# A change to a kernel

A Trainium2 kernel in Tile. Each change is traced through the code before it is run; then its result is given, and at the end why.

## The inputs

From the reference program:

~~~python
D_MODEL = 1024
BATCH = 1
SEQ = 256
DEPTH = 2
D_MIX = D_MODEL
HEAD_DIM = 64
A_HEADS = 6
A_DIM = A_HEADS * HEAD_DIM
IDX_HEADS = 4
IDX_DIM = 64
TOPK_MAX = 256
Q_BLOCK = 128
B_HEADS = 6
B_DK = 64
B_DV = 64
B_DIM = B_HEADS * B_DV
HGRN_CHUNK = 64
C_GROUPS = 4
C_DIM = D_MIX - A_DIM - B_DIM
C_GROUP_DIM = C_DIM // C_GROUPS
C_CHUNK = 128
ROPE_THETA = 10000.0
F_DENSE = 2816
N_EXPERTS = 8
TOP_K = 2
F_EXPERT = 3584
N_DENSE = (DEPTH + 1) // 2
N_MOE = DEPTH // 2
EPS = 1e-6
IN_WIDTHS = (A_DIM, HEAD_DIM, HEAD_DIM, IDX_HEADS * IDX_DIM, IDX_DIM, IDX_HEADS, B_HEADS * B_DK, B_HEADS * B_DK, B_HEADS * B_DV, B_HEADS * B_DV, 2 * C_DIM)
IN_DIM = sum(IN_WIDTHS)
N_MEM = 256
SC_WIDTH = D_MODEL // 2
SC_GROUPS = 8
CONV_K = 3
POOL_WIDTH = D_MODEL // 2
POOL_WINDOWS = (2, 4, 8, 16)
POOL_GROUP = POOL_WIDTH // len(POOL_WINDOWS)
EVEN_IN = 3 * SC_WIDTH + POOL_WIDTH
EVEN_MIX = SC_WIDTH + POOL_WIDTH
ML_HEADS = 4
ML_HEAD_DIM = 128
ML_WIDTH = ML_HEADS * ML_HEAD_DIM
def setup_inputs(seed=0):
    out = dict(first_inputs(seed))
    for name, value in second_inputs(seed + 1).items():
        if name != "x":
            out[name + "_2"] = value
    return out
def setup_inputs(seed=0):
    import zlib
    import numpy as np
    out = dict(_drawn_inputs(seed))
    spreads = {}
    factors = {'hgrn_out_norm': 4.284,
     'gmlp_vnorm_g': 5.027,
     'gmlp_vnorm_b': 3.792,
     'gmlp_b_s': 6.053,
     'norm_xattn_g_2': 8.0,
     'mem_norm_g_2': 5.849,
     'od_q_norm_g_2': 8.0,
     'od_kv_norm_g_2': 8.0,
     'od_ml_norm_g_2': 3.313}
    for name, (base, spread) in spreads.items():
        noise = np.random.default_rng([zlib.crc32(name.encode()), seed]).standard_normal(out[name].shape)
        drawn = base * np.exp(spread * noise) if base else spread * noise
        out[name] = __import__('jax').numpy.asarray(drawn.astype(out[name].dtype))
    for name, factor in factors.items():
        out[name] = (out[name] * factor).astype(out[name].dtype)
    return out
~~~

## The kernel

This version passes the check below. Parts that the changes do not touch are left out, as marked.

~~~python
import math
from contextlib import ExitStack
import concourse.bass as bass
import concourse.tile as tile
from concourse import mybir
from concourse.masks import make_identity
F32 = mybir.dt.float32
F32R = mybir.dt.float32r
I32 = mybir.dt.int32
U32 = mybir.dt.uint32
AF = mybir.ActivationFunctionType
OP = mybir.AluOpType
AX = mybir.AxisListType
P = 128
D = 1024
T = 256
EPS = 1e-6
NEG = -1.0e38
REPL = -3.0e38
BIG = -1.0e30
class Body:
    def __init__(self, ctx, tc, a, out):
        self.ctx, self.tc, self.nc, self.a, self.out = ctx, tc, tc.nc, a, out
        self.n = 0
        self.dbg = {}
    def pool(self, name, bufs=1, psum=False, ctx=None):
        kw = dict(space=bass.MemoryType.PSUM) if psum else {}
        return (ctx or self.ctx).enter_context(self.tc.tile_pool(name=name, bufs=bufs, **kw))
    def t(self, pool, shape, tag, dtype=F32, bufs=None):
        self.n += 1
        kw = {} if bufs is None else dict(bufs=bufs)
        return pool.tile(list(shape), dtype, name=f"{tag}_{self.n}", tag=tag, **kw)
    def c(self, shape, tag, dtype=F32):
        return self.t(self.cst, shape, tag, dtype)
    def acc(self, n=512):
        return self.t(self.psA, [P, 512], "acc")[:, :n]
    def ps(self):
        return self.t(self.psT, [P, 512], "ps")
    def dump(self, name, xs):
        if name in self.dbg:
            for b in range(2):
                self.nc.sync.dma_start(self.dbg[name][:, b, :], xs[b])
    def raw_tile(self, W, kt0, nkt, n0, n):
        key = (W.tensor.name, W.offset, kt0, nkt, n0, n)
        if key in self.early:
            return self.early.pop(key)
        r = self.raw([P, nkt, n])
        self.nc.sync.dma_start(r, W[kt0 * P:(kt0 + nkt) * P, n0:n0 + n].rearrange("(k p) n -> p k n", p=P))
        return r
    def raw(self, shape, dtype=F32):
        pools = self.rawps
        self.nraw += 1
        return self.t(pools[self.nraw % len(pools)], shape, "raw", dtype)
    def fetch(self, W, kt0, nkt, n0, n):
        r = self.raw_tile(W, kt0, nkt, n0, n)
        self.early[(W.tensor.name, W.offset, kt0, nkt, n0, n)] = r
    def wsplit(self, r, nkt, n):
        nc = self.nc
        step = max(1, 1024 // n)
        parts = []
        for k0 in range(0, nkt, step):
            m = min(step, nkt - k0)
            wh = self.t(self.whp, [P, m, n], "wh", F32R)
            wl = self.t(self.wlp, [P, m, n], "wl", F32R)
            nc.scalar.activation(wh, r[:, k0:k0 + m, :], AF.Copy)
            nc.vector.tensor_tensor(wl, r[:, k0:k0 + m, :], wh.bitcast(F32), op=OP.subtract)
            parts.append((wh, wl))
        return lambda k: tuple(w[:, k % step, :] for w in parts[k // step])
    def wtile(self, W, kt0, nkt, n0, n):
        return self.wsplit(self.raw_tile(W, kt0, nkt, n0, n), nkt, n)
    def mm3(self, ac, hi, lo, wh, wl, first, last):
        nc = self.nc
        nc.tensor.matmul(ac, hi, wh, start=first, stop=False)
        nc.tensor.matmul(ac, hi, wl, start=False, stop=False)
        nc.tensor.matmul(ac, lo, wh, start=False, stop=last)
    def g_lin_a(self, acts, W, kts, n0, n, accs, done=None, kstep=None):
        kstep = kstep or max(1, min(kts, 2048 // n))
        for k0 in range(0, kts, kstep):
            nk = min(kstep, kts - k0)
            wt = self.wtile(W, k0, nk, n0, n)
            for i, ac in enumerate(accs):
                for k in range(nk):
                    self.mm3(ac, *acts(i, k0 + k), *wt(k), k0 + k == 0, k0 + k == kts - 1)
            yield
        if done:
            done(accs)
    def lin_a(self, *a, **k):
        for _ in self.g_lin_a(*a, **k):
            pass
    def g_lin_b(self, hh, hl, W, kts, n0, nft, cb):
        nc = self.nc
        per = max(1, min(2, 2048 // (kts * P)))
        for f0 in range(0, nft, per):
            nf = min(per, nft - f0)
            acc = self.acc()
            wt = self.wtile(W, 0, kts, n0 + f0 * P, nf * P)
            for f in range(nf):
                ac = acc[:, f * T:(f + 1) * T]
                for k in range(kts):
                    lh, ll = (w[:, f * P:(f + 1) * P] for w in wt(k))
                    nc.tensor.matmul(ac, lh, hh[:, k, :], start=k == 0, stop=False)
                    nc.tensor.matmul(ac, lh, hl[:, k, :], start=False, stop=False)
                    nc.tensor.matmul(ac, ll, hh[:, k, :], start=False, stop=k == kts - 1)
            for f in range(nf):
                cb(f0 + f, acc[:, f * T:(f + 1) * T])
            yield
    def lin_b(self, *a):
        for _ in self.g_lin_b(*a):
            pass
    def down(self, acts, W, kts, nb, done, tail=1, hook=None, order=None):
        accs = [[self.acc() for _ in range(2)] for _ in range(nb)]
        starts = list(order or range(0, kts, 2))
        begin, end = starts[0], starts[-1] + 1
        head, rest = starts[:-tail], starts[-tail:]
        def mms(b, k, w):
            hi, lo = acts(b, k)
            for h in range(2):
                sl = slice(h * 512, (h + 1) * 512)
                self.mm3(accs[b][h], hi, lo, w[0][:, sl], w[1][:, sl], k == begin, k == end)
        for k0 in head:
            wt = self.wtile(W, k0, 2, 0, D)
            for k in range(2):
                for b in range(nb):
                    mms(b, k0 + k, wt(k))
            if hook:
                hook(k0)
        wts = [(k0, self.wtile(W, k0, 2, 0, D)) for k0 in rest]
        for b in range(nb):
            for k0, wt in wts:
                for k in range(2):
                    mms(b, k0 + k, wt(k))
        for b in range(nb):
            done(b, accs[b])
    def weave(self, *gens):
        live = [(g, n) for g, n in gens]
        while live:
            for item in list(live):
                g, n = item
                for _ in range(n):
                    if next(g, self) is self:
                        live.remove(item)
                        break
    def transpose(self, out, in_, m):
        self.nc.tensor.transpose(out, in_, self.ident[:m, :m])
    def split(self, src, hi, lo):
        self.nc.scalar.activation(hi, src, AF.Copy)
        self.nc.vector.tensor_tensor(lo, src, hi.bitcast(F32), op=OP.subtract)
    def to_T(self, src, n, hi, lo):
        for g in range(0, n, 4):
            m = min(4, n - g)
            pt = self.ps()
            for q in range(m):
                self.transpose(pt[:, q * P:(q + 1) * P], src[:, (g + q) * P:(g + q + 1) * P], P)
            v = pt[:, :m * P].rearrange("p (a b) -> p a b", b=P)
            self.split(v, hi[:, g:g + m, :], lo[:, g:g + m, :])
    def rpow(self, ss, n, scale, pool, tag):
        nc = self.nc
        ms = self.t(pool, [P, n], tag + "_m", bufs=2)
        nc.gpsimd.tensor_scalar(ms, ss, scale, EPS, op0=OP.mult, op1=OP.add)
        r = self.t(pool, [P, n], tag + "_r", bufs=2)
        nc.gpsimd.tensor_tensor(r, ms, self.mhalf.to_broadcast([P, n]), op=OP.pow)
        return r
    def rstd(self, x, d):
        nc = self.nc
# ... lines 165 to 173 left out
        nc.gpsimd.tensor_tensor(r, ms, self.mhalf, op=OP.pow)
        return r
    def diag(self, rs):
        dg = self.t(self.sm, [P, P], "dg", bufs=2)
        self.nc.vector.tensor_scalar(dg, self.ident, rs, None, op0=OP.mult)
        return dg
    def norm_block(self, x, n, put, rs=None):
        nc = self.nc
        rs = self.rstd(x, n * P) if rs is None else rs
        dg = self.diag(rs)
        for g in range(0, n, 4):
            m = min(4, n - g)
            pt = self.ps()
            for q in range(m):
                nc.tensor.matmul(pt[:, q * P:(q + 1) * P], x[:, (g + q) * P:(g + q + 1) * P], dg, start=True, stop=True)
            put(g, pt[:, :m * P].rearrange("p (a b) -> p a b", b=P))
        return rs
    def norm_T(self, xs, gcol, shcol=None, full=None, n=8, pools=None, tags=("hTh", "hTl"), known=(None, None)):
        nc = self.nc
# ... lines 193 to 195 left out
        for b, x in enumerate(xs):
            def put(g, pv, b=b):
                m = pv.shape[1]
                t32 = None
                if shcol is not None and full is None:
                    t32 = self.t(self.sm, [P, 4, P], "junk", bufs=2)
                for q in range(m):
# ... lines 203 to 205 left out
                    if full is not None:
                        if k % 2:
                            nc.vector.tensor_scalar(full[:, k, tk], v, gc, shcol[:, k:k + 1], op0=OP.mult, op1=OP.add)
                        else:
                            nc.scalar.activation(full[:, k, tk], v, AF.Identity, scale=gc, bias=shcol[:, k:k + 1])
                    elif shcol is None:
                        nc.scalar.activation(hh[:, k, tk], v, AF.Copy, scale=gc)
                        nc.vector.scalar_tensor_tensor(hl[:, k, tk], v, gc, hh[:, k, tk].bitcast(F32), op0=OP.mult, op1=OP.subtract)
                    else:
                        nc.scalar.activation(t32[:, q, :], v, AF.Identity, scale=gc, bias=shcol[:, k:k + 1])
                if t32 is not None:
# ... lines 217 to 220 left out
        if full is not None:
            return rss
        return hh, hl
    def tok(self, hh, hl):
        return lambda i, kt: (hh[:, kt, i * P:(i + 1) * P], hl[:, kt, i * P:(i + 1) * P])
    def resid(self, b, accs, gb=None):
        nc = self.nc
        for h, acc in enumerate(accs):
            xs = self.x[b][:, h * 512:(h + 1) * 512]
            if gb is None:
                nc.vector.tensor_tensor(xs, xs, acc, op=OP.add)
            else:
                tmp = self.t(self.sm, [P, 512], "junk", bufs=2)
                nc.vector.tensor_tensor(tmp, acc, gb[:, h * 512:(h + 1) * 512], op=OP.mult)
                nc.vector.tensor_tensor(xs, xs, tmp, op=OP.add)
    def bcast(self, pool, ap1d, n, tag):
        r = self.t(pool, [P, n], tag)
        self.nc.sync.dma_start(r, ap1d.partition_broadcast(P))
        return r
    def columns(self, tag, items):
        nc = self.nc
        rows = sum(n for _, _, n in items)
        with ExitStack() as ctx:
            r = self.t(self.pool("rows" + tag, 1, ctx=ctx), [rows, P], "rows")
            o = 0
# ... lines 246 to 256 left out
    def setup(self):
# ... lines 258 to 261 left out
        self.rawps = [self.pool("raw", 4)] * 4
        self.whp = self.pool("wh", 4)
        self.wlp = self.pool("wl", 4)
        self.psA = self.pool("psA", 4, psum=True)
        self.psT = self.pool("psT", 4, psum=True)
        self.early, self.nraw, self.cols = {}, 0, {}
        self.rows = lambda ap, s: ap.rearrange(s, p=P)
        self.ident = self.c([P, P], "ident")
# ... lines 270 to 281 left out
    def load_x(self):
        self.x = []
        for b in range(2):
            x = self.t(self.io, [P, D], f"x{b}")
            self.nc.sync.dma_start(x, self.a["x"][0, b * P:(b + 1) * P, :])
            self.x.append(x)
    def constants_a(self):
        nc, a = self.nc, self.a
        rows = self.rows
        self.columns("colsA", [
            ("g_mix", rows(a["g_norm_mix"], "l (t p) -> (l t) p"), 16),
            ("g_ffn", rows(a["g_norm_ffn"], "l (t p) -> (l t) p"), 16),
            ("lb", rows(a["hgrn_lb_logits"], "l (t p) -> (l t) p"), 6),
            ("b_s", a["gmlp_b_s"].rearrange("l g t -> (l g) t"), 8),
        ])
    def tables(self):
        nc, a = self.nc, self.a
        tctx = ExitStack()
        self.tmp = self.pool("tmp", 1, ctx=tctx)
        inv = self.bcast(self.tmp, a["rope_inv"][0], 48, "inv")
        self.rope = {}
        for tag, key, o, h in (("A", "positions", 0, 32), ("B", "positions_2", 32, 16)):
            pi = self.t(self.tmp, [P, 2], "pi" + tag, I32)
            nc.scalar.dma_start(pi, a[key][0].rearrange("(b p) -> p b", p=P))
            pf = self.t(self.tmp, [P, 2], "pf" + tag)
            nc.vector.tensor_copy(pf, pi)
# ... lines 308 to 350 left out
        for _ in range(4):
# ... lines 352 to 360 left out
    def g_ada(self, l, j, out):
        nc, a = self.nc, self.a
        ap, bufs, abufs = self.adap
# ... lines 364 to 373 left out
        if j in (2, 5):
            for h in range(2):
# ... lines 376 to 378 left out
                nc.scalar.activation(out[:, sl], pt, AF.Copy)
        else:
            pt = self.ps()
            for q in range(8):
                nc.tensor.matmul(pt[:, q:q + 1], ac[:, q * P:(q + 1) * P], self.one, start=True, stop=True)
            nc.vector.tensor_copy(out, pt[:, :8])
    def g_ada_norm(self, l, j):
        nc = self.nc
        sh = self.c([P, 8], f"sh{l}{j}")
        sc = self.c([P, 8], f"sc{l}{j}")
        gs = self.c([P, 8], f"gs{l}{j}")
        yield from self.g_ada(l, j + 1, sc)
        g = self.cols["g_ffn" if j else "g_mix"][:, l * 8:l * 8 + 8]
        nc.vector.scalar_tensor_tensor(gs, sc, 1.0, g, op0=OP.add, op1=OP.mult)
        yield from self.g_ada(l, j, sh)
        self.mod[l, j] = (sh, gs)
    def g_ada_gate(self, l, j):
        gb = self.t(self.gates[j], [P, D], f"gb{j}")
        yield from self.g_ada(l, j, gb)
        self.mod[l, j] = gb
    def side_step(self):
        while self.side:
            if next(self.side[0], self) is not self:
                return
            self.side.pop(0)
    def side_flush(self):
        while self.side:
            self.side_step()
    def rope_apply(self, src, dst, cs, sn, nh, h, pool, tag):
        nc = self.nc
        b2 = lambda ap, w: ap[:, None, :].to_broadcast([P, nh, w])
        t2 = self.t(pool, [P, nh, 2 * h], tag)
        nc.vector.tensor_tensor(t2[:, :, :h], src[:, :, h:], b2(sn[:, :h], h), op=OP.mult)
        nc.vector.tensor_tensor(t2[:, :, h:], src[:, :, :h], b2(sn[:, h:], h), op=OP.mult)
        nc.vector.tensor_tensor(dst, src, b2(cs, 2 * h), op=OP.mult)
        nc.vector.tensor_tensor(dst, dst, t2, op=OP.add)
    def g_attend(self, pool, j, nh, dv, logits, scale, bias, v, tag, res, halves=1, pb=1):
        nc = self.nc
        nb = j + 1
        S = nb * P
# ... lines 419 to 438 left out
        def finish(grp, pT):
            for q, (h, s) in enumerate(grp):
                nc.tensor.matmul(o[:, h * dv:(h + 1) * dv], pT[:, q, :], v(h, s), start=s == 0, stop=s == nb - 1)
# ... lines 442 to 456 left out
    def scaled(self, pool, o, rs, nh, dv, tag, bufs=None):
        r = self.t(pool, [P, nh, dv], tag, bufs=bufs)
        self.nc.vector.tensor_tensor(r, o[:, :nh * dv].rearrange("p (h d) -> p h d", d=dv),
                                     rs[:, :, None].to_broadcast([P, nh, dv]), op=OP.mult)
        return r.rearrange("p h d -> p (h d)")
    def g_dsa(self, pool, st):
        nc = self.nc
# ... lines 464 to 499 left out
    def g_dsa_block(self, pool, j, st):
# ... lines 501 to 504 left out
        S = (j + 1) * P
        score = self.t(pool, [P, T], "dsc", bufs=2)
        pts = []
        for h in range(4):
# ... lines 509 to 513 left out
            if h == 0:
                nc.vector.tensor_scalar(score[:, :S], v, 0.0, iw[:, j, 0:1], op0=OP.max, op1=OP.mult)
            else:
                rl = self.t(pool, [P, T], "drl", bufs=2)
                nc.scalar.activation(rl[:, :S], v, AF.Relu)
# ... lines 519 to 534 left out
        def logits(h, ps, j=j, S=S):
            bp = 64 * (h % 2)
            nc.tensor.matmul(ps, qkT[bp:bp + 64, h // 2, j * P:(j + 1) * P], qkT[bp:bp + 64, 3, :S], start=True, stop=True)
# ... lines 538 to 545 left out
    def lbounds(self):
        nc = self.nc
        lb = self.cols["lb"]
        d = self.c([P, 6], "lbd")
        nc.vector.tensor_tensor(d[:, 0:3], lb[:, 3:6], lb[:, 0:3], op=OP.subtract)
        nc.vector.tensor_scalar(d[:, 3:6], d[:, 0:3], -1.0, None, op0=OP.mult)
        return self.logsig(d, [P, 6], self.cst, "lbls")
    def logsig(self, f, shape, pool, tag, etag=None):
        nc = self.nc
        e = self.t(pool, shape, etag or tag + "e", bufs=3 if etag else None)
        nc.scalar.activation(e, f, AF.Abs)
        nc.scalar.activation(e, e, AF.Exp, scale=-1.0)
        nc.scalar.activation(e, e, AF.Ln, bias=self.one[:shape[0]])
        o = self.t(pool, shape, tag + "o")
        nc.vector.scalar_tensor_tensor(o, f, 0.0, e, op0=OP.min, op1=OP.subtract)
        return o
    def g_hgrn(self, pool, l, st):
        nc = self.nc
# ... lines 564 to 569 left out
        LB = self.t(pool, shp, "hLB")
# ... lines 571 to 573 left out
        else:
            b3 = lambda ap: ap[:, :, None].to_broadcast(shp)
            lbc = self.lbounds()
            A, C = b3(lbc[:, 0:3]), b3(lbc[:, 3:6])
# ... lines 578 to 592 left out
        B = self.t(pool, shp, "hf")
# ... lines 594 to 599 left out
        at = self.t(pool, [P, 12, 64], "hat")
        def products(src_s, src_t, job, level=0):
            for q in range(2):
                pt = self.ps()
                rw = slice(64 * q, 64 * q + 64)
                for c in range(6):
                    b, f = c // 3, c % 3
                    for u in range(1 if level == 6 else 2):
                        s0 = b * P + 64 * u
                        t0 = s0 + 64 if level == 6 else s0
                        nc.tensor.matmul(pt[64 * u:64 * u + 64, c * 64:(c + 1) * 64], src_s[rw, f, s0:s0 + 64], src_t[rw, f, t0:t0 + 64], start=True, stop=True)
                job(q * 6, pt[:, :384].rearrange("p (a b) -> p a b", b=64))
        def factors(j):
            L = 1 << j
            v = lambda ap: ap.rearrange("p f (n w) -> p (f n) w", w=2 * L)
            M = self.t(pool, shp, "hM", bufs=3)
            mid = v(B)[:, :, L - 1:L].to_broadcast([P, 3 * T // (2 * L), L])
            nc.vector.tensor_tensor(v(M)[:, :, :L], v(LB)[:, :, :L], mid, op=OP.add)
            if j < 7:
                nc.vector.tensor_tensor(v(M)[:, :, L:], v(B)[:, :, L:], mid, op=OP.subtract)
                nc.scalar.activation(fl(M), fl(M), AF.Exp)
            else:
                nc.scalar.activation(v(M)[:, :, :L], v(M)[:, :, :L], AF.Exp)
                nc.scalar.activation(v(M)[:, :, L:], v(B)[:, :, L:], AF.Exp)
            nc.vector.tensor_tensor(v(M)[:, :, L:], v(M)[:, :, L:], v(qT)[:, :, L:], op=OP.mult)
            return M
        while not st.get("fq"):
            yield
        idb = self.id64[:, None, :].to_broadcast([P, 6, 64])
        M = factors(0)
# ... lines 630 to 632 left out
        for j in range(8):
            cur = M
            if j < 7:
                M = factors(j + 1)
# ... lines 637 to 639 left out
            elif j == 6:
                x2 = self.t(pool, [P, 12, 64], "hLB")
                products(cur, cur, lambda c0, pv: nc.scalar.activation(x2[:64, c0:c0 + 6, :], pv[:64], AF.Copy), 6)
                nc.scalar.activation(x2[64:, :, :], at[64:, :, :], AF.Copy)
            else:
                a01 = self.t(pool, [P, 6, P], "hlso")
                for q in range(2):
# ... lines 647 to 669 left out
    def headnorm(self, pool, o, nh, d, tag, sqtag, otag, bufs=2):
        nc = self.nc
        sq = self.t(pool, [P, nh * d], sqtag, bufs=bufs)
        nc.scalar.activation(sq, o[:, :nh * d], AF.Square)
        ss = self.t(pool, [P, nh], tag + "ss", bufs=2)
        nc.vector.tensor_reduce(ss, sq.rearrange("p (h d) -> p h d", d=d), AX.X, OP.add)
        rs = self.rpow(ss, nh, 1.0 / d, pool, tag)
        return self.scaled(pool, o, rs, nh, d, otag, bufs)
    def g_gmlp(self, pool, l, st):
        nc, a = self.nc, self.a
# ... lines 680 to 720 left out
    def mixer_a(self, l, side):
        nc, a = self.nc, self.a
        sh1, gs1 = self.mod[l, 0]
        W = a["w_in"][l]
        hh, hl = self.norm_T(self.x, gs1, sh1)
        with ExitStack() as ctx:
            pool = self.pool(f"mixA{l}", 1, ctx=ctx)
            acts = self.tok(hh, hl)
# ... lines 729 to 760 left out
            def sides():
                for g in side:
                    yield from g
            with ExitStack() as dctx:
                dp = self.pool(f"dsa{l}", 1, ctx=dctx)
                gp = self.pool(f"gmlp{l}", 1, ctx=dctx)
                self.weave((stream(), 1), (self.g_dsa(dp, st), 3), (self.g_dsa_block(dp, 1, st), 2), (self.g_dsa_block(dp, 0, st), 2), (self.g_hgrn(pool, l, st), 1), (self.g_gmlp(gp, l, st), 1), (sides(), 1))
            g1 = self.mod[l, 2]
            self.down(self.tok(st["mh"], st["ml"]), a["w_out"][l], 8, 2, lambda b, ac: self.resid(b, ac, g1), order=(6, 0, 2, 4))
    def ffn(self, hh, hl, Wg, g0, Wu, u0, F, Wd, done):
        nc = self.nc
        with ExitStack() as ctx:
            pool = self.pool(f"ffn{self.n}", 1, ctx=ctx)
            acts = self.tok(hh, hl)
            aT = []
            pend = None
            def turn(s, th, tl, m):
                for b in range(2):
                    self.to_T(s[b], m, th[:, :, b * P:(b + 1) * P], tl[:, :, b * P:(b + 1) * P])
            for f0 in range(0, F, 512):
                n = min(512, F - f0)
                m = n // P
                ag = [self.acc(n) for _ in range(2)]
                for _ in self.g_lin_a(acts, Wg, 8, g0 + f0, n, ag, kstep=4):
                    self.side_step()
                if pend:
# ... lines 787 to 790 left out
                au = [self.acc(n) for _ in range(2)]
                for _ in self.g_lin_a(acts, Wu, 8, u0 + f0, n, au, kstep=4):
                    self.side_step()
                th = self.t(pool, [P, m, T], "fth", F32R, bufs=6)
# ... lines 795 to 799 left out
            def fa(i, kt):
                th, tl = aT[kt // 4]
                return th[:, kt % 4, i * P:(i + 1) * P], tl[:, kt % 4, i * P:(i + 1) * P]
            def hook(k0):
                if k0 == 0:
                    turn(*pend)
                self.side_step()
            self.down(fa, Wd, F // P, 2, done, hook=hook)
    def ffn_a(self):
        a = self.a
        sh, gs = self.mod[0, 3]
        hh, hl = self.norm_T(self.x, gs, sh)
        self.side = [self.g_ada_gate(0, 5), self.g_ada_norm(1, 0), self.g_ada_gate(1, 2), self.g_ada_norm(1, 3)]
        def done(b, ac):
            self.side_flush()
            self.resid(b, ac, self.mod[0, 5])
        self.ffn(hh, hl, a["ffn_w_gate"][0], 0, a["ffn_w_up"][0], 0, 2816, a["ffn_w_down"][0], done)
    def moe(self):
        nc, a = self.nc, self.a
        sh, gs = self.mod[1, 3]
        self.ovf = self.t(self.cst, [1, 1], "ovf", I32)
        self.rt = self.t(self.cst, [P, 2, 24], "route")
        mctx = ExitStack()
        more = self.pool("raw2", 4, ctx=mctx)
        pool = self.pool("moe", 1, ctx=mctx)
        if self.second:
            kv = self.mem_kv(1, (more, more), pool, ("raw", "raw"), ("y0", "y1"))
            next(kv)
        else:
            kv = iter(())
        self.setup_b()
        with ExitStack() as fctx:
            self.moe_start(pool, self.pool("raw3", 4, ctx=fctx), kv, sh, gs)
        self.rawps = self.rawps + [more] * 4
        self.ethp = self.pool("eth", 1, ctx=mctx)
        self.y = [self.t(pool, [P, D], f"y{b}") for b in range(2)]
        tail = None
        for e in range(8):
            if e == 4:
                for W in (a["moe_w_gate"][0, e], a["moe_w_up"][0, e]):
                    for k0 in (0, 4):
                        self.fetch(W, k0, 4, 0, 512)
                if tail:
                    tail()
                    tail = None
                self.overflow(pool, sh, gs)
                for _ in self.g_prep(pool, e, sh, gs):
                    pass
            tail = self.expert(pool, e, sh, gs, tail)
        g2 = self.mod[1, 5]
        if self.ends:
            gfin = self.bcast(pool, a["g_final"], D, "xg32")
        for b in range(2):
            nc.vector.tensor_tensor(self.y[b], self.y[b], g2, op=OP.mult)
            nc.vector.tensor_tensor(self.x[b], self.x[b], self.y[b], op=OP.add)
        tail()
        if self.ends:
            self.first_end(gfin)
        self.rawps = self.rawps[:4]
        mctx.close()
    def moe_start(self, pool, first, kv, sh, gs):
        a = self.a
        rawps, self.rawps = self.rawps, [first]
        for W in (a["moe_w_gate"][0, 0], a["moe_w_up"][0, 0]):
            for k0 in (0, 4):
                self.fetch(W, k0, 4, 0, 512)
        self.rawps = rawps
        def main():
            yield from self.g_route(sh, gs)
            yield from self.g_prep(pool, 0, sh, gs)
        self.weave((main(), 1), (kv, 1))
        xg = self.prepped[1]
        acts = lambda i, k: (xg[:, 0, k, :], xg[:, 1, k, :])
        self.first = [self.acc(), self.acc()]
        self.lin_a(acts, a["moe_w_gate"][0, 0], 8, 0, 512, self.first[:1])
        self.lin_a(acts, a["moe_w_up"][0, 0], 8, 0, 512, self.first[1:])
    def g_route(self, sh, gs):
        nc = self.nc
        G, slot = self.rt[:, :, 0:8], self.rt[:, :, 8:16]
        with ExitStack() as ctx:
            rp = self.pool("route", 1, ctx=ctx)
            wr = self.t(rp, [P, 8, 8], "wr")
            nc.scalar.dma_start(wr, self.a["moe_w_router"][0].rearrange("(k p) e -> p k e", p=P))
            hT = self.t(self.io, [P, 8, T], "hTh")
            rss = self.norm_T(self.x, gs, sh, full=hT)
            yield
            sel = self.t(rp, [P, 2, 8], "rsel")
# ... lines 887 to 905 left out
                nc.scalar.activation(e[:, 1:2], e[:, 1:2], AF.Exp)
                nc.vector.tensor_scalar(e[:, 2:3], e[:, 1:2], 1.0, None, op0=OP.add)
                nc.vector.reciprocal(e[:, 0:1], e[:, 2:3])
                nc.vector.tensor_tensor(e[:, 1:2], e[:, 1:2], e[:, 0:1], op=OP.mult)
                nc.vector.tensor_scalar(G[:, b, :], oh[:, 0, :], e[:, 0:1], None, op0=OP.mult)
                nc.vector.scalar_tensor_tensor(G[:, b, :], oh[:, 1, :], e[:, 1:2], G[:, b, :], op0=OP.mult, op1=OP.add)
                yield
            pr = self.ps()
            nc.tensor.matmul(pr[:, 0:8], self.tri_lt, sel[:, 0, :], start=True, stop=True)
            nc.tensor.matmul(pr[:, 8:16], self.ones[:, :P], sel[:, 0, :], start=True, stop=False)
            nc.tensor.matmul(pr[:, 8:16], self.tri_lt, sel[:, 1, :], start=False, stop=True)
            nc.tensor.matmul(pr[:, 16:24], self.ones[:, :P], sel[:, 0, :], start=True, stop=False)
            nc.tensor.matmul(pr[:, 16:24], self.ones[:, :P], sel[:, 1, :], start=False, stop=True)
            ns = self.t(rp, [P, 2, 8], "rns")
            nc.vector.tensor_scalar(ns, sel, -4096.0, 4096.0, op0=OP.mult, op1=OP.add)
            nc.vector.tensor_tensor(slot, pr[:, 0:16].rearrange("p (b e) -> p b e", e=8), ns, op=OP.add)
            mc = self.t(rp, [P, 1], "rmc")
            nc.vector.tensor_reduce(mc, pr[:, 16:24], AX.X, OP.max)
            nc.vector.tensor_scalar(mc, mc, 128.0, None, op0=OP.is_gt)
            nc.vector.tensor_copy(self.ovf, mc[0:1, :])
    def g_prep(self, pool, e, sh, gs, first=0):
        nc = self.nc
        oh = self.t(pool, [P, 2, P], "oh")
        on = self.t(pool, [P, 2, P], "ohn")
        io = self.iota
        if first:
            io = self.t(pool, [P, P], "iota2")
            nc.vector.tensor_scalar(io, self.iota, float(first), None, op0=OP.add)
        for b in range(2):
            nc.vector.tensor_scalar(oh[:, b, :], io, self.rt[:, b, 8 + e:9 + e], None, op0=OP.is_equal)
            nc.vector.tensor_scalar(on[:, b, :], oh[:, b, :], self.rt[:, b, 16:17], None, op0=OP.mult)
        pt = self.ps()
        for b in range(2):
            self.transpose(pt[:, b * P:(b + 1) * P], oh[:, b, :], P)
        for b in range(2):
            nc.tensor.matmul(pt[:, T:T + 1], oh[:, b, :], self.rt[:, b, e:e + 1], start=b == 0, stop=b == 1)
        gate = self.t(pool, [P, 1], "ohg", bufs=2)
        nc.vector.tensor_copy(gate, pt[:, T:T + 1])
        ohT = self.t(pool, [P, T], "ohT", F32R, bufs=2)
        nc.scalar.activation(ohT, pt[:, :T], AF.Copy)
        yield
        x32 = self.t(pool, [P, 8, P], "xg32")
        xg = None
        if not first:
            xg = self.t(self.io, [P, 2, 8, P], "hTl" if e % 2 else "hTh", F32R)
        for g in range(0, 8, 4):
            pt = self.ps()
            for q in range(4):
                for b in range(2):
                    nc.tensor.matmul(pt[:, q * P:(q + 1) * P], self.x[b][:, (g + q) * P:(g + q + 1) * P], on[:, b, :], start=b == 0, stop=b == 1)
            for q in range(4):
                k = g + q
                nc.scalar.activation(x32[:, k, :], pt[:, q * P:(q + 1) * P], AF.Identity, scale=gs[:, k:k + 1], bias=sh[:, k:k + 1])
            yield
        if not first:
            nc.scalar.activation(xg[:, 0], x32, AF.Copy)
            nc.vector.tensor_tensor(xg[:, 1], x32, xg[:, 0].bitcast(F32), op=OP.subtract)
        self.prepped = (x32, xg, ohT, gate)
    def expert(self, pool, e, sh, gs, tail):
        nc, a = self.nc, self.a
        x32, xg, ohT, gate = self.prepped
        acts = lambda i, k: (xg[:, 0, k, :], xg[:, 1, k, :])
        nxt = self.g_prep(pool, e + 1, sh, gs) if e < 7 and e != 3 else iter(())
        aT = []
        pend = None
        for g in range(7):
            f0 = g * 512
            if self.first:
                ag, au = self.first
                self.first = None
            else:
                ag, au = self.acc(), None
                self.lin_a(acts, a["moe_w_gate"][0, e], 8, f0, 512, [ag])
            s = self.t(pool, [P, 512], "es", bufs=2)
            nc.scalar.activation(s, ag, AF.Silu)
            if pend:
                self.to_T(*pend)
            if g == 0 and tail:
                tail()
            if au is None:
                au = self.acc()
                self.lin_a(acts, a["moe_w_up"][0, e], 8, f0, 512, [au])
            nc.vector.scalar_tensor_tensor(s, au, gate, s, op0=OP.mult, op1=OP.mult)
            th = self.t(self.ethp, [P, 4, P], "eth", F32R, bufs=8)
            tl = self.t(self.ethp, [P, 4, P], "etl", F32R, bufs=8)
            pend = (s, 4, th, tl)
            aT.append((th, tl))
            if g in (3, 4, 5, 6):
                next(nxt, None)
        acc = []
        def fa(i, k):
            th, tl = aT[k // 4]
            return th[:, k % 4, :], tl[:, k % 4, :]
        def hook(k0):
            if k0 == 0:
                self.to_T(*pend)
            next(nxt, None)
        self.down(fa, a["moe_w_down"][0, e], 28, 1, lambda b, ac: acc.extend(ac), hook=hook)
        def rest():
            parts = []
            for h in range(2):
                ohi = self.t(pool, [P, 512], f"eoh{h}", F32R)
                olo = self.t(pool, [P, 512], f"eol{h}", F32R)
                self.split(acc[h], ohi, olo)
                parts.append((ohi, olo))
            for b in range(2):
                for h, (ohi, olo) in enumerate(parts):
                    sl = slice(h * 512, (h + 1) * 512)
                    pt = self.ps()
                    nc.tensor.matmul(pt, ohT[:, b * P:(b + 1) * P], ohi, start=True, stop=False)
                    nc.tensor.matmul(pt, ohT[:, b * P:(b + 1) * P], olo, start=False, stop=True)
                    if e == 0:
                        nc.scalar.activation(self.y[b][:, sl], pt, AF.Copy)
                    elif e == 7:
                        tmp = self.t(self.sm, [P, 512], "junk", bufs=2)
                        nc.vector.tensor_tensor(tmp, pt, self.mod[1, 5][:, sl], op=OP.mult)
                        nc.vector.tensor_tensor(self.x[b][:, sl], self.x[b][:, sl], tmp, op=OP.add)
                    else:
                        nc.vector.tensor_tensor(self.y[b][:, sl], self.y[b][:, sl], pt, op=OP.add)
        return rest
    def overflow(self, pool, sh, gs):
        flag = self.nc.values_load(self.ovf[0:1, 0:1], min_val=0, max_val=1)
        with self.tc.If(flag > 0):
            for e in range(8):
                for _ in self.g_prep(pool, e, sh, gs, P):
                    pass
                self.expert_rest(pool, e)
    def expert_rest(self, pool, e):
        nc, a = self.nc, self.a
        x32, _, ohT, gate = self.prepped
        def raw(W, k0, nk, n0, n):
            r = self.t(self.whp, [P, nk, n], "wh")
            nc.sync.dma_start(r, W[k0 * P:(k0 + nk) * P, n0:n0 + n].rearrange("(k p) n -> p k n", p=P))
            return r
        acts = []
        for f0 in range(0, 3584, 512):
            s = self.t(pool, [P, 512], "es", bufs=2)
            for up, W in enumerate((a["moe_w_gate"][0, e], a["moe_w_up"][0, e])):
                ac = self.acc()
                for k0 in range(0, 8, 2):
                    r = raw(W, k0, 2, f0, 512)
                    for k in range(2):
                        nc.tensor.matmul(ac, x32[:, k0 + k, :], r[:, k, :], start=k0 + k == 0, stop=k0 + k == 7)
                if up:
                    nc.vector.scalar_tensor_tensor(s, ac, gate, s, op0=OP.mult, op1=OP.mult)
                else:
                    nc.scalar.activation(s, ac, AF.Silu)
            pt = self.ps()
            for q in range(4):
                self.transpose(pt[:, q * P:(q + 1) * P], s[:, q * P:(q + 1) * P], P)
            act = self.t(self.ethp, [P, 4, P], "eth", bufs=8)
            nc.vector.tensor_copy(act, pt.rearrange("p (a b) -> p a b", b=P))
            acts.append(act)
        accs = [self.acc() for _ in range(2)]
        for k in range(28):
            r = raw(a["moe_w_down"][0, e], k, 1, 0, D)
            for h in range(2):
                nc.tensor.matmul(accs[h], acts[k // 4][:, k % 4, :], r[:, 0, h * 512:(h + 1) * 512], start=k == 0, stop=k == 27)
        for h in range(2):
            sl = slice(h * 512, (h + 1) * 512)
            o = self.t(pool, [P, 512], "eoh0")
            nc.scalar.activation(o, accs[h], AF.Copy)
            for b in range(2):
                pt = self.ps()
                nc.tensor.matmul(pt, ohT[:, b * P:(b + 1) * P].bitcast(F32), o, start=True, stop=True)
                nc.vector.tensor_tensor(self.y[b][:, sl], self.y[b][:, sl], pt, op=OP.add)
    def setup_b(self):
        a, nc, rows = self.a, self.nc, self.rows
# ... lines 1074 to 1087 left out
    def first_end(self, gb):
# ... lines 1089 to 1092 left out
        for b in range(2):
            x, xg = self.x[b], xgs[:, b, :]
            ss = self.t(self.sm, [P, 4], "ss4", bufs=2)
            for h in range(2):
                sl = slice(h * 512, (h + 1) * 512)
                j0 = self.t(self.sm, [P, 512], "junk", bufs=2)
                nc.scalar.activation(j0, x[:, sl], AF.Square, accum_out=ss[:, h:h + 1])
                nc.vector.tensor_tensor(xg[:, sl], x[:, sl], gb[:, sl], op=OP.mult)
                j1 = self.t(self.sm, [P, 512], "junk", bufs=2)
                if h:
                    nc.vector.tensor_tensor_reduce(j1, xg[:, sl], xg[:, sl], 1.0, 0.0, OP.mult, OP.add, ss[:, 2 + h:3 + h])
                else:
                    nc.scalar.activation(j1, xg[:, sl], AF.Square, accum_out=ss[:, 2 + h:3 + h])
            r = self.t(self.sm, [P, 4], "rs4", bufs=2)
            col = lambda k: r[:, k:k + 1]
# ... lines 1108 to 1114 left out
            nc.vector.tensor_tensor(col(3), col(3), col(1), op=OP.mult)
            self.pre.append((xg, col(3)))
            nc.scalar.activation(x, xg, AF.Copy, scale=col(1))
        self.dump("E", self.x)
    def final_norm(self, gb, store=None):
        nc = self.nc
        for b in range(2):
            x = self.x[b]
            rs = self.rstd(x, D)
            for h in range(2):
                sl = slice(h * 512, (h + 1) * 512)
                nc.vector.scalar_tensor_tensor(x[:, sl], x[:, sl], rs, gb[:, sl], op0=OP.mult, op1=OP.mult)
                if store is not None:
                    nc.sync.dma_start(store[0, b * P:(b + 1) * P, sl], x[:, sl])
    def even(self):
        nc, a = self.nc, self.a
        W = a["ev_w_in_2"][0]
        with ExitStack() as ctx:
            pool = self.pool("even", 1, ctx=ctx)
            xs, rss = zip(*self.pre) if self.pre else (self.x, (None, None))
            hh, hl = self.norm_T(xs, self.cols["mix2"][:, 0:8], pools=(pool, pool), known=rss)
            mh = self.t(pool, [P, 8, T], "mh", F32R)
# ... lines 1137 to 1150 left out
            for g in range(4):
# ... lines 1152 to 1155 left out
                nc.vector.tensor_tensor(inv[:, g, :], inv[:, g, :], xb[:, g, :], op=OP.subtract)
                src, dst = dst, (s1 if dst is s0 else s0)
            gc = self.t(pool, [P, 4, T], "gc")
            self.lin_b(hh, hl, W, 8, 512, 4, lambda f, ps: nc.scalar.activation(gc[:, f, :], ps, AF.Copy))
# ... lines 1160 to 1171 left out
            for f in range(4):
                nc.vector.tensor_scalar(cv[:, f, :], u[:, f, :], w[:, 8 + f:9 + f], None, op0=OP.mult)
                nc.vector.scalar_tensor_tensor(cv[:, f, 1:], u[:, f, :T - 1], w[:, 4 + f:5 + f], cv[:, f, 1:], op0=OP.mult, op1=OP.add)
                nc.vector.scalar_tensor_tensor(cv[:, f, 2:], u[:, f, :T - 2], w[:, f:f + 1], cv[:, f, 2:], op0=OP.mult, op1=OP.add)
            def gate(f, ps):
                nc.vector.tensor_tensor(cv[:, f, :], cv[:, f, :], ps, op=OP.mult)
                self.split(cv[:, f, :], mh[:, f, :], ml[:, f, :])
            self.lin_b(hh, hl, W, 8, 0, 4, gate)
            self.down(self.tok(mh, ml), a["ev_w_out_2"][0], 8, 2, self.resid, order=(4, 6, 0, 2))
    def mem_kv(self, l, hpools, opool=None, htags=("hTh", "hTl"), otags=("kT", "kv")):
# ... lines 1182 to 1187 left out
        W = a["xattn_wkv_2"][l]
        kT = self.t(opool, [P, 4, T], otags[0]) if opool else self.raw([P, 4, T])
        yield from self.g_lin_b(hh, hl, W, 8, 0, 4, lambda f, ps: nc.scalar.activation(kT[:, f, :], ps, AF.Copy))
        nc.gpsimd.dma_start(self.kvd[l][:, :1024], kT.rearrange("p h t -> p (h t)"))
        ac = [self.acc() for _ in range(2)]
        yield from self.g_lin_a(self.tok(hh, hl), W, 8, 512, 512, ac)
        v = self.t(opool, [P, 2, 512], otags[1]) if opool else self.raw([P, 2, 512])
        for b in range(2):
            nc.vector.tensor_copy(v[:, b, :], ac[b])
        nc.gpsimd.dma_start(self.kvd[l][:, 1024:], v.rearrange("p b n -> p (b n)"))
    def xattn(self, l):
        nc, a = self.nc, self.a
        sc = 128 ** -0.5
        with ExitStack() as ctx:
            pool = self.pool(f"xat{l}", 1, ctx=ctx)
            kv = self.t(pool, [P, 2048], "xkv")
# ... lines 1204 to 1241 left out
            for h in range(4):
                po = self.ps()
                for s in range(2):
                    nc.tensor.matmul(po[:, :T], v[:, s, h * P:(h + 1) * P], pTs[h][:, s, :], start=s == 0, stop=s == 1)
                self.split(po[:, :T], mh[:, h, :], ml[:, h, :])
            self.down(self.tok(mh, ml), a["xattn_wo_2"][l], 4, 2, self.resid)
    def ffn_b(self, l):
        a = self.a
        hh, hl = self.norm_T(self.x, self.cols["ffn2"][:, l * 8:l * 8 + 8])
        W = a["ffn_w_gate_up_2"][l]
        self.ffn(hh, hl, W, 0, W, 2816, 2816, a["ffn_w_down_2"][l], self.resid)
    def odd(self):
# ... lines 1254 to 1256 left out
        W = a["od_w_in_2"][0]
        with ExitStack() as ctx:
            pool = self.pool("odd", 1, ctx=ctx)
            fctx = ExitStack()
            fpool = self.pool("mlaf", 1, ctx=fctx)
            gq = self.t(fpool, [P, 2, 392], "gq")
# ... lines 1263 to 1296 left out
            fctx.close()
            with ExitStack() as actx:
                apool = self.pool("matt", 1, ctx=actx)
                self.weave((self.g_mla(apool, st), 1), (self.g_mlstm(pool, apool, st), 1))
            self.down(self.tok(st["mh"], st["ml"]), a["od_w_out_2"][0], 8, 2, self.resid, order=(4, 6, 0, 2))
    def g_ml_gates(self, pool, gq, st):
# ... lines 1303 to 1315 left out
        B = self.t(pool, [4, T], "mB")
# ... lines 1317 to 1319 left out
        M = self.t(pool, [4, T], "mM")
# ... lines 1321 to 1425 left out
    def g_mla(self, pool, st):
        nc = self.nc
        qT, kT, vS = st["mla"]
        for j in (1, 0):
            S = (j + 1) * P
            def logits(h, ps, j=j, S=S):
                nc.tensor.matmul(ps, qT[:, h, j * P:(j + 1) * P], kT[:, h, :S], start=True, stop=True)
# ... lines 1433 to 1438 left out
    def run(self, stages="ABCDEFGHIJK"):
        on = lambda s: s in stages
        self.mod, self.side, self.pre, self.ends, self.second = {}, [], None, on("E"), on("J")
        self.setup()
        self.dram = self.ctx.enter_context(self.tc.tile_pool(name="dram", bufs=1, space=bass.MemoryType.DRAM))
        gctx = ExitStack()
        actx = ExitStack()
        gates5 = self.pool("gates5", 1, ctx=gctx)
        adap = self.pool("adaw", 1, ctx=actx)
        self.gates = {5: gates5, 2: self.pool("gates2", 1, ctx=actx)}
        self.kvd = {}
        self.constants_a()
        with ExitStack() as kctx:
            kp = self.pool("kv0", 1, ctx=kctx)
            self.adap = (self.pool("ada0", 1, ctx=kctx), 11, 2)
            if on("G"):
                for _ in self.mem_kv(0, (kp, kp), kp):
                    pass
            self.tables()
            self.load_x()
            if on("A"):
                for _ in self.g_ada_norm(0, 0):
                    pass
        self.adap = (adap, 3, 1)
        need = lambda *g: [None for x in g for _ in x]
# ... lines 1464 to 1500 left out
def body(tc, a, out, stages=None, dbg=None):
    with ExitStack() as ctx:
        b = Body(ctx, tc, a, out)
        b.dbg = dbg or {}
        b.run(*([stages] if stages else []))
_INS = ['x', 'c', 'positions', 'w_ada', 'b_ada', 'g_norm_mix', 'g_norm_ffn', 'w_in', 'w_out', 'hgrn_lb_logits',
# ... lines 1507 to 1512 left out
_OUTS = [((1, 256, 1024), 'float32')]
def _rope_inv():
    import numpy as np
    f = [10000.0 ** (-np.arange(n) / n) for n in (32, 16)]
    return np.concatenate(f).astype(np.float32)[None, :]
def kernel(**inputs):
# ... lines 1519 to 1526 left out
    for name in _INS + ["rope_inv"]:
        a = _np.ascontiguousarray(inputs[name])
        arrays[f"in_{name}_dram"] = a
        args[name] = nc.dram_tensor(f"in_{name}_dram", a.shape, _mybir.dt.from_np(a.dtype), kind="ExternalInput").ap()
    shape, dtype = _OUTS[0]
    out = nc.dram_tensor("out_0_dram", shape, _mybir.dt.from_np(_np.dtype(dtype)), kind="ExternalOutput").ap()
# ... lines 1533 to 1537 left out
~~~

## The check

Each version is built for the chip and then run in the instruction-level simulator with its race detector on. The run must end, and the outputs must be finite and agree with the reference within bounds. A version can fail by a data race, a semaphore race, a deadlock, NaN or inf, wrong values, a read of memory that it has not written, or a refusal by the build. The simulator fills memory that was never written with NaN and refuses most reads of bytes that still belong to an earlier tile. Tile gives a tile its slot at its first write; tiles of one tag take their slots in the order in which the code first writes them, while other ready work may be reordered; a deadlock over slots is found when the kernel is built. The race detector takes semaphore waits and drains, with what follows from them, as order. Queue order serves between TensorE's matmuls and transposes, except in the row-tile case below; on another engine it does not order a compute instruction's write after an earlier compute instruction's read, whatever the distance. It also counts as data races, when nothing orders them, two engines on one PSUM bank and 32-partition quadrant, reads included; two matmuls from different row tiles of one tiling mode into one bank and quadrant; and two Pool instructions in which different Q7 cores both read or both write the same 16 partitions, the cores being counted from each operand's start partition. A wait on an engine's compute instruction covers its earlier compute instructions. Most reads of SBUF or PSUM bytes last written under another tensor's name are refused, padding included.

## Change 1, to the kernel above

~~~diff
--- before.py
+++ after.py
@@ -67,7 +67,13 @@
             parts.append((wh, wl))
         return lambda k: tuple(w[:, k % step, :] for w in parts[k // step])
     def wtile(self, W, kt0, nkt, n0, n):
+        key = (W.tensor.name, W.offset, kt0, nkt, n0, n, "split")
+        if key in self.early:
+            return self.early.pop(key)
         return self.wsplit(self.raw_tile(W, kt0, nkt, n0, n), nkt, n)
+    def fetch_split(self, W, kt0, nkt, n0, n):
+        w = self.wtile(W, kt0, nkt, n0, n)
+        self.early[(W.tensor.name, W.offset, kt0, nkt, n0, n, "split")] = w
     def mm3(self, ac, hi, lo, wh, wl, first, last):
         nc = self.nc
         nc.tensor.matmul(ac, hi, wh, start=first, stop=False)
@@ -834,17 +840,20 @@
         self.ethp = self.pool("eth", 1, ctx=mctx)
         self.y = [self.t(pool, [P, D], f"y{b}") for b in range(2)]
         tail = None
+        flag = nc.values_load(self.ovf[0:1, 0:1], min_val=0, max_val=1)
         for e in range(8):
             if e == 4:
-                for W in (a["moe_w_gate"][0, e], a["moe_w_up"][0, e]):
+                Wg, Wu = a["moe_w_gate"][0, e], a["moe_w_up"][0, e]
+                self.fetch_split(Wg, 0, 4, 0, 512)
+                self.fetch(Wg, 4, 4, 0, 512)
+                for k0 in (0, 4):
+                    self.fetch(Wu, k0, 4, 0, 512)
+                for W in (Wg, Wu):
                     for k0 in (0, 4):
-                        self.fetch(W, k0, 4, 0, 512)
-                if tail:
-                    tail()
-                    tail = None
-                self.overflow(pool, sh, gs)
-                for _ in self.g_prep(pool, e, sh, gs):
-                    pass
+                        self.fetch(W, k0, 4, 512, 512)
+                tail()
+                tail = None
+                self.overflow(pool, sh, gs, flag)
             tail = self.expert(pool, e, sh, gs, tail)
         g2 = self.mod[1, 5]
         if self.ends:
@@ -939,9 +948,10 @@
             self.transpose(pt[:, b * P:(b + 1) * P], oh[:, b, :], P)
         for b in range(2):
             nc.tensor.matmul(pt[:, T:T + 1], oh[:, b, :], self.rt[:, b, e:e + 1], start=b == 0, stop=b == 1)
-        gate = self.t(pool, [P, 1], "ohg", bufs=2)
+        v = "v" if first else ""
+        gate = self.t(pool, [P, 1], "ohg" + v, bufs=1 if first else 2)
         nc.vector.tensor_copy(gate, pt[:, T:T + 1])
-        ohT = self.t(pool, [P, T], "ohT", F32R, bufs=2)
+        ohT = self.t(pool, [P, T], "ohT" + v, F32R, bufs=1 if first else 2)
         nc.scalar.activation(ohT, pt[:, :T], AF.Copy)
         yield
         x32 = self.t(pool, [P, 8, P], "xg32")
@@ -960,12 +970,15 @@
         if not first:
             nc.scalar.activation(xg[:, 0], x32, AF.Copy)
             nc.vector.tensor_tensor(xg[:, 1], x32, xg[:, 0].bitcast(F32), op=OP.subtract)
-        self.prepped = (x32, xg, ohT, gate)
+        if first:
+            self.over = (x32, ohT, gate)
+        else:
+            self.prepped = (x32, xg, ohT, gate)
     def expert(self, pool, e, sh, gs, tail):
         nc, a = self.nc, self.a
         x32, xg, ohT, gate = self.prepped
         acts = lambda i, k: (xg[:, 0, k, :], xg[:, 1, k, :])
-        nxt = self.g_prep(pool, e + 1, sh, gs) if e < 7 and e != 3 else iter(())
+        nxt = self.g_prep(pool, e + 1, sh, gs) if e < 7 else iter(())
         aT = []
         pend = None
         for g in range(7):
@@ -1023,18 +1036,18 @@
                     else:
                         nc.vector.tensor_tensor(self.y[b][:, sl], self.y[b][:, sl], pt, op=OP.add)
         return rest
-    def overflow(self, pool, sh, gs):
-        flag = self.nc.values_load(self.ovf[0:1, 0:1], min_val=0, max_val=1)
+    def overflow(self, pool, sh, gs, flag):
         with self.tc.If(flag > 0):
             for e in range(8):
-                for _ in self.g_prep(pool, e, sh, gs, P):
-                    pass
-                self.expert_rest(pool, e)
-    def expert_rest(self, pool, e):
+                with ExitStack() as ctx:
+                    for _ in self.g_prep(pool, e, sh, gs, P):
+                        pass
+                    self.expert_rest(pool, self.pool(f"over{e}", 2, ctx=ctx), e)
+    def expert_rest(self, pool, wpool, e):
         nc, a = self.nc, self.a
-        x32, _, ohT, gate = self.prepped
+        x32, ohT, gate = self.over
         def raw(W, k0, nk, n0, n):
-            r = self.t(self.whp, [P, nk, n], "wh")
+            r = self.t(wpool, [P, nk, n], "ow")
             nc.sync.dma_start(r, W[k0 * P:(k0 + nk) * P, n0:n0 + n].rearrange("(k p) n -> p k n", p=P))
             return r
         acts = []
~~~

### Trace

1. Hunks in order.
- `wtile` gains a lookup of a `"split"` key; new `fetch_split` stores a `wsplit` result. Tags `raw`, `wh`, `wl`.
- `moe`: `values_load` of `ovf` moves ahead of the expert loop. At `e == 4`: one `fetch_split`, seven `fetch` (four before), and the `g_prep(4)` after `overflow` is removed.
- `g_prep`: with `first`, tags become `ohgv` and `ohTv`, one slot each, in pool `moe`.
- `g_prep` stores `self.over` when `first`, else `self.prepped`.
- `expert`: `nxt` now runs for `e == 3`, so `g_prep(4)` is traced inside expert 3.
- `overflow` and `expert_rest`: new pool `over{e}` with 2 slots, tag `ow`, replaces `whp`.

2. Raw slots. `self.rawps = self.rawps + [more] * 4` gives eight entries: indices 0–3 are pool `raw` (4 slots), 4–7 are `raw2` (4 slots). `raw` picks `pools[self.nraw % len(pools)]`. The `e == 4` block makes eight consecutive calls: one in `fetch_split`, then Wg(4,0), Wu(0,0), Wu(4,0), Wg(0,512), Wg(4,512), Wu(0,512), Wu(4,512). Eight consecutive residues modulo 8 put four tiles in each pool, whatever the start.
Are those slots free before the `If`? The previous raw tiles belong to `down` of expert 3 and are read by `wsplit`, traced earlier. In pool `raw2` the tag `raw` was also used by `mem_kv(1, ...)` through `htags`; those tiles are read by `g_lin_b` and `g_lin_a` inside `moe_start`. Seven tiles stay live across the `If`; the eighth is released after its split. Inside the `If`, `expert_rest` calls its local `raw`, which uses `wpool`, and `g_prep` calls no `self.raw`. No raw slot is wanted there.

3. Keys. `lin_a(acts, W, 8, f0, 512, [ag])` has `kstep = max(1, min(8, 2048 // 512)) = 4`, so `wtile` is called with `(0, 4)` and `(4, 4)`. Expert 4, g=0, gate: `(0,4,0,512,"split")` is popped, then `(4,4,0,512)` through `raw_tile`. Up: `(0,4,0,512)` and `(4,4,0,512)`. At g=1, `f0 = 512`: gate k0=0,4, then up k0=0,4. All eight entries are popped. At g=2 the ninth call lands on the pool of the `fetch_split` tile, whose slot was released. Tensor name and offset enter the key by the same expression `a["moe_w_gate"][0, e]` on both sides, so the weights match.

4. `wh` and `wl` across the `If`. `step = max(1, 1024 // 512) = 2`, so `fetch_split` makes two `wh` and two `wl` tiles of [128,2,512], 4 KiB per partition each. Before it, `down` with `tail=1` holds one `wtile(W, 26, 2, 0, D)`: step 1, two `wh`, two `wl`. Two plus two fits `self.pool("wh", 4)`. Does anything take `wh` between the split and its matmuls? `tail()` is `rest`, using `eoh`, `eol`, `ps`. The `If` used `self.t(self.whp, ..., "wh")`, and now reads `self.t(wpool, [P, nk, n], "ow")`. That line removes the competing use. After the `If`, the second `wtile` takes the other two slots.

5. `g_prep(4)` inside expert 3. It has three yields, so four `next` calls finish it: g=3, 4, 5, 6. At g=6 the `xg` writes are traced and `self.prepped` is set, before `expert(4)` unpacks it. Tag check for `xg`: e=4 gives `"hTh"`; expert 3 reads `"hTl"`; the previous `"hTh"` tile is expert 2's, with its last matmul at g=6 of expert 2. It lives across the `If`. Does the `If` want `hTh`? `if not first:` guards the allocation, and `first = P` there, so it does not.

6. `ohT` and `ohg`, two slots each. ohT(2) is read by `rest` of expert 2, traced at `g == 0 and tail` in expert 3. ohT(4) is written at g=3 of expert 3 into that slot. ohT(3) is read in `tail()` before the `If`. ohT(4) and gate(4) remain live through the `If`. Inside, `"ohT" + v` and `"ohg" + v` are separate tags. With one slot: ohTv(e) is written by `nc.scalar.activation(ohT, pt[:, :T], AF.Copy)` and last read by the final matmuls of `expert_rest(e)`; ohTv(e+1) is traced after those. Those matmuls need `o`, written on ScalarE earlier in code order than the ohTv(e+1) write, so no cycle forms. ohgv(e) is last read at `f0 = 3072`, before ohgv(e+1). Both are written by `g_prep` before any read. After the `If`, ohT(5) at g=3 of expert 4 takes the slot of ohT(3).

7. Single-slot tags shared with the `If`: `oh`, `ohn`, `xg32`. For expert 4, `oh` is last read by the transposes and the gate matmul, `on` by the gather matmuls, `x32` by `nc.vector.tensor_tensor(xg[:, 1], x32, ...)`. All are traced in expert 3. `expert` unpacks `x32` and never reads it; `acts` reads only `xg`. The three slots are therefore released ahead of the `If`. `self.over` keeps the overflow triple from replacing `self.prepped`, so expert 4 uses its own `xg`, `ohT`, `gate`.

8. PSUM. `rest` of expert 3 splits both `acc` halves and drains four `ps` tiles before the `If`. The `pt` tiles of `g_prep(4)` are drained within each segment. `fetch_split` touches no PSUM. All four `acc` and four `ps` slots are available inside.

9. `ow` tiles. Shapes [128,2,512] and [128,1,1024] in fp32, 4096 bytes each; two slots make 8192 bytes per partition. Trip k0=0 takes slot 0, k0=2 slot 1, k0=4 waits for the two matmuls on slot 0, which need only `x32` and `ac`. In the down loop, k=27 follows the same alternation. The pool closes with its `ExitStack` on each `e`, after its last reader. Both matmul operands stay fp32 in SBUF.

10. Space. New bytes per partition: 8192 (`over`), 1024 (`ohTv`, 256 fp32), 4 plus padding (`ohgv`); about 9 KiB. `raw3`, four slots of 8 KiB, is closed by `fctx` before `eth` opens; `eth` and `etl` take 8 × 2 KiB each, 32 KiB, the same amount, so `raw3` leaves no slack. The pools of `setup`, `setup_b` and `run` are partly left out, so the total against the roughly 208 KiB usable that the Trainium skill's "SBUF — State Buffer" gives cannot be formed.

11. `values_load`. `ovf` is written by `nc.vector.tensor_copy(self.ovf, mc[0:1, :])` in `g_route`, inside `moe_start`, which is traced before the new position; nothing writes `ovf` again. The value is held over four experts of static code with no dynamic loop. How long such a register may live, the Trainium skill does not say. The waits removed with the old `g_prep(4)` call are tile dependencies that move with it into expert 3.

12. Weighing. Every slot count closes: raw 4+4, `wh` 2 of 4 held with no user inside the `If`, `ohT` and `ohg` split off by tag. Values for expert 4 come from the same `rt` and `x`, which stay unchanged until expert 7's tail. The open point is SBUF space, 9 KiB more with no visible total, which would be a refusal at build; the printed lines do not show it. The riskiest new access is the pre-split `wh` pair held across the `If`, closed by `r = self.t(wpool, [P, nk, n], "ow")`. The forecast is a pass, with real doubt over space.

Verdict before the run: it passes the check (chance of passing: 57 in 100).

### Result

The version passed the check.

## Why change 1 passed

A near version deadlocked:

~~~text
DeadlockException: Deadlock detected!
Tile wh_2232_10301 (needed by I-10254, BassTileConditionalBlock from kernel.py::1038) is waiting for a slot of tag 'wh' of pool 'wh' (bufs=4); only 2 of that tag's slots are held (by wh_2210_10232, wh_2212_10236), but this control-flow block can't start until as many are free as its body uses.
Tile raw_3362_14331 (needed by I-14332, InstDMACopy from kernel.py::48) is waiting for a slot of tag 'raw' of pool 'raw' (bufs=4); all of that tag's slots are held by raw_2214_10240, raw_2219_10250, raw_2220_10252, raw_3357_14309.
[cut]
~~~

From that version to this one:

~~~diff
--- before.py
+++ after.py
@@ -852,4 +852,6 @@
                     for k0 in (0, 4):
                         self.fetch(W, k0, 4, 512, 512)
+                tail()
+                tail = None
                 self.overflow(pool, sh, gs, flag)
             tail = self.expert(pool, e, sh, gs, tail)
@@ -948,7 +950,7 @@
             nc.tensor.matmul(pt[:, T:T + 1], oh[:, b, :], self.rt[:, b, e:e + 1], start=b == 0, stop=b == 1)
         v = "v" if first else ""
-        gate = self.t(pool, [P, 1], "ohg" + v, bufs=2)
+        gate = self.t(pool, [P, 1], "ohg" + v, bufs=1 if first else 2)
         nc.vector.tensor_copy(gate, pt[:, T:T + 1])
-        ohT = self.t(pool, [P, T], "ohT" + v, F32R, bufs=2)
+        ohT = self.t(pool, [P, T], "ohT" + v, F32R, bufs=1 if first else 2)
         nc.scalar.activation(ohT, pt[:, :T], AF.Copy)
         yield
@@ -1038,12 +1040,13 @@
         with self.tc.If(flag > 0):
             for e in range(8):
-                for _ in self.g_prep(pool, e, sh, gs, P):
-                    pass
-                self.expert_rest(pool, e)
-    def expert_rest(self, pool, e):
+                with ExitStack() as ctx:
+                    for _ in self.g_prep(pool, e, sh, gs, P):
+                        pass
+                    self.expert_rest(pool, self.pool(f"over{e}", 2, ctx=ctx), e)
+    def expert_rest(self, pool, wpool, e):
         nc, a = self.nc, self.a
         x32, ohT, gate = self.over
         def raw(W, k0, nk, n0, n):
-            r = self.t(self.whp, [P, nk, n], "wh")
+            r = self.t(wpool, [P, nk, n], "ow")
             nc.sync.dma_start(r, W[k0 * P:(k0 + nk) * P, n0:n0 + n].rearrange("(k p) n -> p k n", p=P))
             return r
~~~

The weak point is `fetch_split(Wg, 0, 4, 0, 512)`. With `step = max(1, 1024 // n)` = 2 it leaves two `wh` tiles (and two `wl`) live from before `with self.tc.If(flag > 0):` until the gate matmuls of expert 4, in a pool of 4 slots.

The deciding rule comes from the message: a control-flow block "can't start until as many are free as its body uses". In the near version `expert_rest` still loaded with `self.t(self.whp, [P, nk, n], "wh")`. Two slots were held, by `wh_2210_10232` and `wh_2212_10236`, the pre-split pair, as the tile counter shows: `wsplit` numbers `wh`, `wl`, `wh`, `wl` as 2210 to 2213, and the seven fetches follow as 2214 to 2220. Their last readers, the gate matmuls of expert 4, are traced after the block and first write an `acc` tile, a tag whose tiles the block writes earlier in code order, so they could not go ahead of the block and the slots never came free. The `raw_3362_14331` wait is likely a consequence. The build found this cycle, so no program resulted.

This version loads with `r = self.t(wpool, [P, nk, n], "ow")` from `over{e}`, so the `If` body uses no `wh` slot. The diff also calls `tail()` before the block, which releases the two `acc` tiles of expert 3, and gives `ohgv` and `ohTv` one slot each. The message is cut, so it does not show whether the near version would also have failed without those lines. The original kernel had the `whp` line too; it was safe because only raw tiles were fetched ahead, and no `wh` tile crossed the block.

The pass is a simulator result; the chip was not run.

The trace in hindsight. The forecast was right. Step 4 decided it: two of four `wh` slots held across the `If`, closed by the `"ow"` line, which is the line the near version lacked for the tag that the message names. Its sum "two plus two fits" covers only the stretch before the block; the block's need for free slots at entry was not stated. Step 7's list of single-slot tags shared with the `If` omits `eoh0`, which `rest` and `expert_rest` both allocate; `tail()` reads and releases it before the block. Step 12 places the first change of `x` slightly late: `moe` adds `self.y[b]` into `self.x[b]` just before the last `tail()`, which is still after every `g_prep`. Step 10 left the space total open because `setup`, `setup_b` and `run` are partly left out; the build accepted the added 9 KiB or so. Step 11's doubt over the longer-lived `values_load` value is settled for the build and simulator only. Step 2's remark on `htags` rested on partly left-out `mem_kv` lines.

To carry over. When a change leaves a tile live across a Tile `If` block, list the tags that the block's body allocates and check that the held tile's tag is either absent there or still has as many free slots as the body uses.
